# A change to a kernel

A Trainium2 kernel in Tile. Each change is traced through the code before it is run; then its result is given, and at the end why.

## The inputs

From the reference program:

~~~python
D_MODEL = 1024
BATCH = 1
SEQ = 512
DEPTH = 1
DEC_BATCH = 1
DEC_SEQ = 512
PAST_LEN = 128
D_RNN = 1280
LRU_BLOCKS = 16
LRU_BW = D_RNN // LRU_BLOCKS
LRU_C = 8.0
LRU_CONV = 4
ATT_GROUPS = ((128, 1), (512, 4), (2048, 16))
N_GROUPS = len(ATT_GROUPS)
HEADS_PER_GROUP = 8
HEAD_DIM = 64
ATT_COLS = N_GROUPS * HEADS_PER_GROUP * HEAD_DIM
ATT_OUT = HEADS_PER_GROUP * HEAD_DIM
ROT_DIM = HEAD_DIM // 4
ROPE_THETA = 500000.0
D_FF = 3 * D_MODEL
FFN_CONV = 3
EPS = 1e-6
NEG = -1e30
IN_COLS = 2 * D_RNN + 3 * ATT_COLS + 2 * D_MODEL
kernel_name = 'hybrid_rglru_dilated_attn_encoder'
_drawn_inputs = setup_inputs
def setup_inputs(seed: int = 0) -> dict:
    key = jax.random.key(seed)
    ks = jax.random.split(key, 24)
    f32 = jnp.float32
    nrm = lambda k, s, sc: jax.random.normal(k, s, f32) * sc
    u = jax.random.uniform(ks[9], (DEPTH, 2, D_RNN), f32, minval=0.9, maxval=0.999)
    a0 = u ** (1.0 / LRU_C)
    lam = jnp.log(a0) - jnp.log1p(-a0)
    return {
        'x_prompt': nrm(ks[0], (BATCH, SEQ, D_MODEL), 1.0),
        'x_sample': nrm(ks[1], (DEC_BATCH, DEC_SEQ, D_MODEL), 1.0),
        'norm1_g': 1.0 + nrm(ks[2], (DEPTH, D_MODEL), 0.02),
        'w_in': nrm(ks[3], (DEPTH, D_MODEL, IN_COLS), D_MODEL ** -0.5),
        'lru_conv_w': nrm(ks[4], (DEPTH, LRU_CONV, D_RNN), LRU_CONV ** -0.5),
        'lru_conv_b': nrm(ks[5], (DEPTH, D_RNN), 0.02),
        'lru_wa': nrm(ks[6], (DEPTH, 2, LRU_BLOCKS, LRU_BW, LRU_BW), LRU_BW ** -0.5),
        'lru_ba': nrm(ks[7], (DEPTH, 2, D_RNN), 0.02),
        'lru_wx': nrm(ks[8], (DEPTH, 2, LRU_BLOCKS, LRU_BW, LRU_BW), LRU_BW ** -0.5),
        'lru_bx': nrm(ks[10], (DEPTH, 2, D_RNN), 0.02),
        'lru_lambda': lam,
        'w_lru_out': nrm(ks[11], (DEPTH, D_RNN, D_MODEL), D_RNN ** -0.5),
        'q_norm_g': 1.0 + nrm(ks[12], (DEPTH, N_GROUPS, HEAD_DIM), 0.02),
        'k_norm_g': 1.0 + nrm(ks[13], (DEPTH, N_GROUPS, HEAD_DIM), 0.02),
        'w_att_out': nrm(ks[14], (DEPTH, ATT_OUT, D_MODEL), ATT_OUT ** -0.5),
        'w_o': nrm(ks[15], (DEPTH, D_MODEL, D_MODEL), D_MODEL ** -0.5),
        'norm2_g': 1.0 + nrm(ks[16], (DEPTH, D_MODEL), 0.02),
        'w_up': nrm(ks[17], (DEPTH, D_MODEL, 2 * D_FF), D_MODEL ** -0.5),
        'ffn_conv_w': nrm(ks[18], (DEPTH, FFN_CONV, D_FF), FFN_CONV ** -0.5),
        'ffn_conv_b': nrm(ks[19], (DEPTH, D_FF), 0.02),
        'w_down': nrm(ks[20], (DEPTH, D_FF, D_MODEL), D_FF ** -0.5),
    }
def setup_inputs(seed=0):
    import zlib
    import numpy as np
    out = dict(_drawn_inputs(seed))
    spreads = {}
    factors = {'norm1_g': 5.418,
     'lru_ba': 21.409,
     'lru_bx': 8.0,
     'q_norm_g': 8.0,
     'k_norm_g': 8.0,
     'norm2_g': 14.489,
     'ffn_conv_b': 21.005}
    for name, (base, spread) in spreads.items():
        noise = np.random.default_rng([zlib.crc32(name.encode()), seed]).standard_normal(out[name].shape)
        drawn = base * np.exp(spread * noise) if base else spread * noise
        out[name] = __import__('jax').numpy.asarray(drawn.astype(out[name].dtype))
    for name, factor in factors.items():
        out[name] = (out[name] * factor).astype(out[name].dtype)
    return out
~~~

## The kernel

This version passes the check below. Parts that the changes do not touch are left out, as marked.

~~~python
from collections import deque
from contextlib import ExitStack
import numpy as np
import concourse.bass as bass
import concourse.tile as tile
from concourse import mybir
from concourse._compat import with_exitstack
from concourse.masks import make_identity
F32 = mybir.dt.float32
F32R = mybir.dt.float32r
AF = mybir.ActivationFunctionType
ALU = mybir.AluOpType
AX = mybir.AxisListType
PSUM = bass.MemoryType.PSUM
DRAM = bass.MemoryType.DRAM
D = 1024
T = 1024
S = 512
RNN = 1280
NB = 16
BW = 80
HD = 64
FF = 3072
KD = D // 128
KR = RNN // 128
NF = FF // 128
EPS = 1e-6
# ... lines 28 to 32 left out
O_ORDER = ((0, 0), (0, 1), (1, 0), (1, 1))
CONST_COLS = 768 + 12 * 32
def shape_consts():
# ... lines 36 to 39 left out
    k = np.arange(128)[None, :]
    g1 = np.abs(p - k) <= 64
    g2 = (p - k) % 4 == 0
    masks = [np.where(m, 0.0, NEG).astype(np.float32) for m in (band, edge, g1, g2)]
    inv = np.float32(THETA) ** (-np.arange(0, ROT, 2, dtype=np.float32) / np.float32(ROT))
    inv = inv.astype(np.float32)
    row = np.arange(128)
    toks = [128 * i + row for i in range(4)]
    toks += [(64 + 128 * i + row) % S for i in range(4)]
    toks += [4 * row + a for a in range(4)]
    tabs = []
    for t in toks:
        ang = (t.astype(np.float32)[:, None] * inv[None, :]).astype(np.float32)
        cs, sn = np.cos(ang).astype(np.float32), np.sin(ang).astype(np.float32)
        tabs += [cs, cs, -sn, sn]
    return np.ascontiguousarray(np.concatenate(masks + tabs, axis=1))
class Stream:
    def __init__(self, specs, load, split, cap, bufs):
        self.specs, self.load, self.split, self.cap, self.bufs = specs, load, split, cap, bufs
# ... lines 59 to 72 stand in the diff
                return
            self.live[ring] += 1
            self.out[self.ns] = self.split(self.specs[self.ns], self.raw.pop(self.ns))
            self.ns += 1
            self.loads()
    def take(self, n):
        if self.ns < self.nu + n:
            self.adv(self.nu + n - self.ns)
        assert self.ns >= self.nu + n
        r = [self.out.pop(self.nu + i) for i in range(n)]
        self.nu += n
        return r
    def open_ring(self, ring):
        self.live[ring] = 0
    def done(self, ring, n):
        self.live[ring] -= n
@with_exitstack
def layer_kernel(ctx: ExitStack, tc: tile.TileContext, xs_in, norm1_g, w_in, conv_w, conv_b, lru_wa, lru_ba,
                 lru_wx, lru_bx, lru_lam, w_lru_out, q_g, k_g, w_att_out, w_o, norm2_g, w_up, fconv_w, fconv_b,
                 w_down, cst, outs):
    nc = tc.nc
    V, A, G, PE, SP = nc.vector, nc.scalar, nc.gpsimd, nc.tensor, nc.sync
    act = nc.scalar.activation
    ctx.enter_context(tc.manual_schedule())
    def open_pool(name, side="left", **kw):
        cm = tc.tile_pool(name=name, bufs=1, side=side, reuse_waits="tile", **kw)
        return cm, cm.__enter__()
    def close(*cms):
        for cm in cms:
            cm.__exit__(None, None, None)
    dram = ctx.enter_context(tc.tile_pool(name="dram", bufs=1, space=DRAM))
    xc_d = dram.tile([RNN, T], F32, name="xc_d")
    h_d = dram.tile([RNN, T], F32, name="h_d")
    y_d = dram.tile([RNN, S], F32, name="y_d")
# ... lines 107 to 112 stand in the diff
    vff = const.tile([128, 96], F32, name="vff")
    srs = [const.tile([128, 2], F32, name=f"sr{i}") for i in range(2)]
    N1, CB, CW, N2 = 0, 8, 18, 58
    def mm3(ps, wh, wl, rh, rl, n, ks=None):
        ks = range(n) if ks is None else ks
        for k in ks:
            a, b = wh(k), rh(k)
            PE.matmul(out=ps, lhsT=a, rhs=b, start=(k == 0), stop=False)
            PE.matmul(out=ps, lhsT=a, rhs=rl(k), start=False, stop=False)
            PE.matmul(out=ps, lhsT=wl(k), rhs=b, start=False, stop=(k == n - 1))
    cm_x, xp = open_pool("xnT")
    xh = xp.tile([128, KD, T + 64], F32R, name="xh")
    xl = xp.tile([128, KD, T + 64], F32R, name="xl")
    cm_ps, ps0 = open_pool("ps0", space=PSUM)
    cm_rp, rpad = open_pool("rpad", side="right")
    rpad.tile([128, 56], F32, name="rpad")
    cm_sa, sa = open_pool("slabs_a", side="right")
    ring_pool = {"a": sa}
    def col_slabs(w, c0, nk):
        out = []
        for k in range(0, nk, 4):
            e = min(nk, k + 4)
            out.append(("a", w[0, 128 * k:128 * e, c0:c0 + 128].rearrange("(k p) n -> p k n", p=128), e - k))
        return out
    def row_slab(w, k, c0, ring="a"):
        return (ring, w[0, 128 * k:128 * k + 128, c0:c0 + 512], 0)
    steps1 = [("L", 0), ("L", 1), ("L", 2)]
    for c in range(3, KR):
        steps1 += [("G", c - 3), ("L", c)]
    steps1 += [("G", c) for c in range(KR - 3, 16)]
    specs = []
    for t, c in steps1:
        specs += col_slabs(w_in, C_LRU + 128 * c if t == "L" else C_GA + 128 * c, KD)
    for i in range(9):
        base = (C_V, C_K, C_Q)[i % 3] + 512 * (i // 3)
        specs += [row_slab(w_in, k, base, "ab"[i % 2]) for k in range(KD)]
    for c in range(KR):
        specs += col_slabs(w_in, C_GATE + 128 * c, KD)
    for b in range(2):
        for c in range(KD):
# ... lines 153 to 190 stand in the diff
    later = []
    def defer(n, fn):
        later.append((now[0] + n, fn))
    def tick():
        now[0] += 1
        due = [x for x in later if x[0] <= now[0]]
        later[:] = [x for x in later if x[0] > now[0]]
        for _, fn in due:
            fn()
    cm_xi, xi = open_pool("xin", side="right")
    xt = []
    for t in range(8):
        x_t = xi.tile([128, D], F32, name=f"xt{t}")
        xt.append(x_t)
    def load_x(t):
        src = xs_in[t // 4]
        SP.dma_start(out=xt[t], in_=src[0, 128 * (t % 4):128 * (t % 4) + 128, :])
    raw128 = xi.tile([66, 128], F32, name="raw128")
# ... lines 209 to 212 left out
    SP.dma_start(out=raw128[N1:N1 + 8], in_=norm1_g[0].rearrange("(c p) -> c p", p=128))
    ws.loads()
    SP.dma_start(out=raw128[CB:CB + 10], in_=conv_b[0].rearrange("(c p) -> c p", p=128))
    SP.dma_start(out=raw128[CW:CW + 40], in_=conv_w[0].rearrange("j (c p) -> (j c) p", p=128))
    SP.dma_start(out=raw128[N2:N2 + 8], in_=norm2_g[0].rearrange("(c p) -> c p", p=128))
    for t in range(4, 8):
        load_x(t)
    SP.dma_start(out=raw80[0:32], in_=lru_ba[0].rearrange("d (n p) -> (d n) p", p=BW))
    SP.dma_start(out=raw80[32:64], in_=lru_bx[0].rearrange("d (n p) -> (d n) p", p=BW))
    SP.dma_start(out=raw80[64:96], in_=lru_lam[0].rearrange("d (n p) -> (d n) p", p=BW))
    SP.dma_start(out=rawff[0:72], in_=fconv_w[0].rearrange("j (c p) -> (j c) p", p=128))
    SP.dma_start(out=rawff[72:96], in_=fconv_b[0].rearrange("(c p) -> c p", p=128))
    make_identity(nc, ident)
    def rms_tile(pool, x_t, dst, eng):
        junk = dst
        if dst is x_t:
            junk = pool.tile([128, D], F32, tag="junk", bufs=1, name="junk")
        sr = srs[0]
        srs.reverse()
        ss, rs = sr[:, 0:1], sr[:, 1:2]
        act(out=junk, in_=x_t, func=AF.Square, accum_out=ss)
        G.tensor_scalar(out=ss, in0=ss, scalar1=1.0 / D, scalar2=EPS, op0=ALU.mult, op1=ALU.add)
        G.tensor_tensor(out=rs, in0=ss, in1=mhalf[:, 0:1], op=ALU.pow)
        if eng is G:
            G.tensor_scalar(out=dst, in0=x_t, scalar1=rs, scalar2=1.0, op0=ALU.mult, op1=ALU.mult)
        else:
            V.tensor_scalar(out=dst, in0=x_t, scalar1=rs, scalar2=None, op0=ALU.mult)
    mhalf = const.tile([128, 8], F32, name="mhalf")
    V.memset(mhalf, -0.5)
    def transpose_block(pst, tiles, k):
        for i in range(4):
            PE.transpose(out=pst[:, 128 * i:128 * i + 128], in_=tiles[i][:, 128 * k:128 * k + 128], identity=ident)
    def tev(pst, gcol, hi, lo):
        act(out=hi, in_=pst, func=AF.Copy, scale=gcol)
        V.scalar_tensor_tensor(out=lo, in0=pst, scalar=gcol, in1=hi, op0=ALU.mult, op1=ALU.subtract)
    def norm_T(b, k):
        pst = ps0.tile([128, 512], F32, tag="t", bufs=4, name="pst")
        transpose_block(pst, xt[4 * b:4 * b + 4], k)
        sl = slice(S * b, S * b + S)
        tev(pst, v128[:, N1 + k:N1 + k + 1], xh[:, k, sl], xl[:, k, sl])
    v80 = const.tile([BW, 96], F32, name="v80")
    def vec_transposes():
        pw = ps0.tile([128, 2, 128], F32, tag="t", bufs=4, name="pw")
        PE.transpose(out=pw[0:BW, 0, 0:96], in_=raw80, identity=ident[0:96, 0:96])
        PE.transpose(out=pw[:, 1, 0:96], in_=rawff, identity=ident[0:96, 0:96])
        V.tensor_copy(out=v80, in_=pw[0:BW, 0, 0:96])
        V.tensor_copy(out=vff, in_=pw[:, 1, 0:96])
    def lru_consts():
        V.tensor_scalar(out=hb, in0=v80[:, 0:64], scalar1=0.5, scalar2=None, op0=ALU.mult)
        lam = v80[:, 64:96]
        tmp = lp.tile([BW, T], F32, tag="w", bufs=3, name="tmp")
        neg, z, r, w = (tmp[:, 32 * i:32 * i + 32] for i in range(4))
        V.tensor_scalar(out=neg, in0=lam, scalar1=-1.0, scalar2=None, op0=ALU.mult)
        V.tensor_tensor(out=z, in0=lam, in1=neg, op=ALU.min)
        V.tensor_scalar(out=neg, in0=neg, scalar1=0.0, scalar2=None, op0=ALU.max)
        act(out=z, in_=z, func=AF.Exp)
        V.tensor_scalar(out=r, in0=z, scalar1=2.0, scalar2=None, op0=ALU.add)
        V.reciprocal(out=r, in_=r)
        V.tensor_tensor(out=z, in0=z, in1=r, op=ALU.mult)
        V.tensor_tensor(out=w, in0=z, in1=z, op=ALU.mult)
        V.tensor_scalar(out=r, in0=w, scalar1=1.0 / 17, scalar2=1.0 / 15, op0=ALU.mult, op1=ALU.add)
# ... lines 274 to 276 left out
        V.tensor_tensor(out=z, in0=z, in1=r, op=ALU.mult)
        V.scalar_tensor_tensor(out=z, in0=z, scalar=2.0, in1=neg, op0=ALU.mult, op1=ALU.add)
        V.tensor_scalar(out=s4, in0=z, scalar1=-4.0, scalar2=None, op0=ALU.mult)
        V.tensor_scalar(out=s2, in0=z, scalar1=-2.0, scalar2=None, op0=ALU.mult)
# ... lines 281 to 298 left out
        SP.dma_start(out=xc8, in_=xc_d[BW * n:BW * n + BW])
# ... lines 300 to 309 left out
    def lru_prep(n):
        b = blk[n]
        x1 = lp.tile([120, T], F32R, tag="x1", bufs=2, name="x1")
        x2 = lp.tile([120, T], F32R, tag="x2", bufs=2, name="x2")
        xlo = lp.tile([BW, T], F32R, tag="xlo", bufs=1, name="xlo")
        A.copy(out=x1[0:BW], in_=b["xc"])
        G.tensor_scalar(out=x2[0:BW], in0=b["xc"], scalar1=1.0, scalar2=1.0, op0=ALU.mult, op1=ALU.mult)
        V.tensor_tensor(out=xlo, in0=b["xc"], in1=x1[0:BW], op=ALU.subtract)
        G.dma_start(out=x1[80:120], in_=xlo[0:40])
        G.dma_start(out=x2[80:120], in_=xlo[40:80])
# ... lines 320 to 322 left out
        V.tensor_copy(out=w1, in_=b["rw"])
        V.tensor_copy(out=wt, in_=b["rw2"])
        V.scalar_tensor_tensor(out=w2, in0=wt, scalar=nmask, in1=b["rw2"], op0=ALU.mult, op1=ALU.add)
        b.update(w1=w1, w2=w2, x1=x1, x2=x2, a={}, w={}, u={})
    def lru_dir(n, d):
        b = blk[n]
        col = 16 * d + n
        th = {}
        for q, nm in ((0, "thr"), (1, "thi")):
# ... lines 332 to 337 left out
            pf = ps[0:BW].rearrange("p b t -> p (b t)")
# ... lines 339 to 346 left out
        V.scalar_tensor_tensor(out=u, in0=th["thi"], scalar=1.0, in1=b["xc"], op0=ALU.add, op1=ALU.mult)
        V.scalar_tensor_tensor(out=u, in0=a, scalar=1.0, in1=u, op0=ALU.add, op1=ALU.mult)
        b["a"][d], b["w"][d], b["u"][d] = a, w, u
    def lru_scan(n):
# ... lines 351 to 353 left out
        hh = []
# ... lines 355 to 366 left out
        V.tensor_tensor(out=hh[0], in0=hh[0], in1=hh[1], op=ALU.add)
        SP.dma_start(out=h_d[BW * n:BW * n + BW], in_=hh[0])
# ... lines 369 to 385 left out
        lru_work.append((0, lambda n=n: lru_second(n)))
# ... lines 387 to 429 left out
    V.tensor_copy(out=xh[:, :, T:T + 64], in_=xh[:, :, 0:64])
    V.tensor_copy(out=xl[:, :, T:T + 64], in_=xl[:, :, 0:64])
# ... lines 432 to 439 left out
    s2 = lp.tile([BW, 32], F32, name="s2")
# ... lines 441 to 449 left out
    cm_ps, ps1 = open_pool("ps1", space=PSUM)
    for s, (typ, c) in enumerate(steps1):
        if s < 2:
            continue
        slabs = ws.take(2)
        ps = ps1.tile([128, 2, 512], F32, tag="m", bufs=2, name="ps")
# ... lines 456 to 475 left out
    cm_ps, ps2 = open_pool("ps2", space=PSUM)
# ... lines 477 to 479 left out
    lo_eng[0] = G
# ... lines 481 to 483 left out
    SP.dma_start(out=msk, in_=cst[:, 0:768])
    SP.dma_start(out=rope, in_=cst[:, 768:CONST_COLS].rearrange("p (t c r) -> p t c r", t=12, c=2))
    SP.dma_start(out=gains[:, 0:3], in_=q_g[0].partition_broadcast(128))
    SP.dma_start(out=gains[:, 3:6], in_=k_g[0].partition_broadcast(128))
    def qk_norm(ps, gi, ri, isq):
        sq = ap.tile([128, 512], F32, tag="sq", bufs=1, name="sq")
        act(out=sq, in_=ps, func=AF.Square)
        ss = ap.tile([128, 8], F32, tag="ss", bufs=2, name="ss")
        rs = ap.tile([128, 8], F32, tag="rs", bufs=2, name="rs")
        V.tensor_reduce(out=ss, in_=sq.rearrange("p (h d) -> p h d", d=HD), axis=AX.X, op=ALU.add)
        G.tensor_scalar(out=ss, in0=ss, scalar1=1.0 / HD, scalar2=EPS, op0=ALU.mult, op1=ALU.add)
        G.tensor_tensor(out=rs, in0=ss, in1=mhalf, op=ALU.pow)
        kn = ap.tile([128, 8, HD], F32, tag="kn", bufs=2, name="kn")
        def scale():
# ... lines 498 to 516 left out
        V.tensor_copy(out=t, in_=pt)
# ... lines 518 to 523 left out
    def add_units(g, qi, qT, keys, mask):
        tl = Unit()
        tl.g, tl.qi, tl.o = g, qi, None
        tl.num = None
        w = 128 * len(keys)
        nh = 512 // w
        for i in range(8 // nh):
            u = Unit()
            h0 = 2 * nh * (i // 2) + i % 2
# ... lines 533 to 535 left out
    def emit_scores(us):
        for u in us:
            u.sp = ps2.tile([128, 512], F32, tag="s", bufs=2, name="sp")
        nk = len(us[0].keys)
        for i in range(len(us[0].heads)):
            for j in range(nk):
                c0 = (i * nk + j) * 128
                for u in us:
                    h, kk = u.heads[i], u.keys[j]
# ... lines 545 to 547 left out
    def emit_qk(u):
# ... lines 549 to 551 left out
        h0 = u.heads[0]
        p = ap.tile([128, nh, u.w], F32, tag="p", bufs=4, name="p")
        V.tensor_tensor(out=p, in0=sp.rearrange("p (h k) -> p h k", h=nh),
                        in1=u.mask.rearrange("p (o k) -> p o k", o=1).to_broadcast([128, nh, u.w]), op=ALU.add)
        mx = u.t.num[:, 512 + h0:512 + h0 + 2 * nh - 1:2]
        V.tensor_reduce(out=mx, in_=p, axis=AX.X, op=ALU.max)
        nm = ap.tile([128, nh], F32, tag="nm", bufs=4, name="nm")
        V.tensor_scalar(out=nm, in0=mx, scalar1=-0.125, scalar2=None, op0=ALU.mult)
        for i in range(nh):
            act(out=p[:, i], in_=p[:, i], func=AF.Exp, scale=0.125, bias=nm[:, i:i + 1],
                accum_out=u.t.num[:, 520 + h0 + 2 * i:521 + h0 + 2 * i])
# ... lines 563 to 569 left out
        V.tensor_copy(out=u.pT, in_=pt)
    ndone = {}
    def emit_pv(u):
        tl = u.t
        if u.first:
            tl.o = ps2.tile([128, 512], F32, tag="o", bufs=1, name="o")
        nk = len(u.keys)
# ... lines 577 to 580 left out
        if u.last:
            A.copy(out=tl.num[:, 0:512], in_=tl.o)
            dst = num_d[tl.g]
# ... lines 584 to 596 left out
    def slot_qk():
# ... lines 598 to 600 left out
        new = [units.popleft(), units.popleft()]
# ... lines 602 to 624 left out
    def pend_T():
        while pend and pend[0][0] <= step[0]:
            _, kn, isq, gg, tt = pend.popleft()
            tT = to_T(kn, isq)
            if not isq:
                kt[gg, tt] = tT
            elif gg == 0:
                ks = [tt, (tt + 1) % 8]
                add_units(0, tt, tT, [(kt[0, x], vt[0, x]) for x in ks], masks["edge" if tt % 4 == 3 else "band"])
            else:
                add_units(gg, tt, tT, [(kt[gg, tt], vt[gg, tt])], masks[gg])
    for ci in range(9):
        g, typ = ci // 3, "vkq"[ci % 3]
        sl8 = ws.take(8)
        order = [7, 0, 1, 2, 3, 4, 5, 6] if (g == 0 and typ == "q") else list(range(8))
        for t in order:
            cols = lhs_cols(g, t, typ == "q")
            ps = ps2.tile([128, 512], F32, tag="proj", bufs=3, name="ps")
            ws.adv(1)
            for hlf in range(2):
                for k in range(4 * hlf, 4 * hlf + 4):
                    hi, lo = sl8[k]
                    a, b = xh[:, k, cols], xl[:, k, cols]
                    PE.matmul(out=ps, lhsT=a, rhs=hi, start=(k == 0), stop=False)
                    PE.matmul(out=ps, lhsT=a, rhs=lo, start=False, stop=False)
                    PE.matmul(out=ps, lhsT=b, rhs=hi, start=False, stop=(k == KD - 1))
                    if ci == 8 and t == order[-1]:
                        ws.done("a", 1)
                        ws.adv(1)
                    if k % 4 == 0:
                        new = slot_qk()
# ... lines 656 to 659 left out
                slot_pt(new)
                tick()
            if typ == "v":
                v_t = ap.tile([128, 512], F32, tag="v", bufs=8, name="v_t")
                A.copy(out=v_t, in_=ps)
                vt[g, t] = v_t
            else:
                if g == 0:
                    ri = (4 if typ == "q" else 0) + t % 4
                else:
                    ri = 8 + t % 4
                kn = qk_norm(ps, g if typ == "q" else 3 + g, ri, typ == "q")
                pend.append((step[0] + 2, kn, typ == "q", g, t))
            step[0] += 1
        if ci < 8:
            ws.done("ab"[ci % 2], 8)
    close(cm_sb)
    cm_3, p3 = open_pool("p3")
    cm_y, yp, oh, ol = None, None, None, None
    held = {}
    yh, yl = {}, {}
    def y_split(c, src):
        yh[c] = yp.tile([128, S], F32R, tag="yh", bufs=KR, name="yh")
        yl[c] = yp.tile([128, S], F32R, tag="yl", bufs=KR, name="yl")
        A.copy(out=yh[c], in_=src)
        V.tensor_tensor(out=yl[c], in0=src, in1=yh[c], op=ALU.subtract)
    def comb_load(t):
        cg = []
        for g in range(3):
            c = p3.tile([128, 528], F32, tag="cg", bufs=6, name="cg")
            SP.dma_start(out=c, in_=num_d[g][128 * t:128 * t + 128, :])
# ... lines 691 to 699 stand in the diff
            V.tensor_tensor(out=d[:, g], in0=cg[g][:, 512:520], in1=m, op=ALU.subtract)
        act(out=d, in_=d, func=AF.Exp, scale=0.125)
        for g in range(3):
            V.tensor_tensor(out=e[:, g], in0=cg[g][:, 520:528], in1=d[:, g], op=ALU.mult)
        V.tensor_tensor(out=m, in0=e[:, 0], in1=e[:, 1], op=ALU.add)
        V.tensor_tensor(out=m, in0=m, in1=e[:, 2], op=ALU.add)
        V.reciprocal(out=m, in_=m)
        for g in range(3):
            V.tensor_tensor(out=d[:, g], in0=d[:, g], in1=m, op=ALU.mult)
            cv = cg[g][:, 0:512].rearrange("p (h c) -> p h c", c=HD)
            V.tensor_tensor(out=cv, in0=cv, in1=d[:, g].rearrange("p (h o) -> p h o", o=1).to_broadcast([128, 8, HD]),
                            op=ALU.mult)
        G.tensor_tensor(out=cg[0][:, 0:512], in0=cg[0][:, 0:512], in1=cg[1][:, 0:512], op=ALU.add)
        G.tensor_tensor(out=cg[0][:, 0:512], in0=cg[0][:, 0:512], in1=cg[2][:, 0:512], op=ALU.add)
        if t >= 4:
            defer(1, lambda: SP.dma_start(out=o_d[128 * (t - 4):128 * (t - 4) + 128, :], in_=cg[0][:, 0:512]))
        else:
            defer(1, lambda: o_transpose(t, cg[0], ps2, "tr"))
    def o_transpose(t, src, pool, tag):
        pt = pool.tile([128, 4, 128], F32, tag=tag, bufs=2 if tag == "tr" else 4, name="pt")
        for j in range(4):
            PE.transpose(out=pt[:, j], in_=src[:, 128 * j:128 * j + 128], identity=ident)
        tl = slice(128 * (t % 4), 128 * (t % 4) + 128)
        A.copy(out=oT["h"][:, :, tl], in_=pt)
        V.tensor_tensor(out=oT["l"][:, :, tl], in0=pt, in1=oT["h"][:, :, tl], op=ALU.subtract)
    def new_oT():
        oT["h"] = op_.tile([128, 4, S], F32R, tag="oh", bufs=1, name="oh")
        oT["l"] = op_.tile([128, 4, S], F32R, tag="ol", bufs=1, name="ol")
    oT = {}
    hts = {}
    def h_load(c):
        for b in range(2):
            t = p3.tile([128, S], F32, tag="hT", bufs=5, name="hT")
            SP.dma_start(out=t, in_=h_d[128 * c:128 * c + 128, S * b:S * b + S])
# ... lines 734 to 736 left out
    for c in range(KR):
        if c == ATT_DONE:
            assert not (units or infl or infl2 or pend)
            close(cm_a)
            cm_y, yp = open_pool("y", side="right")
            cm_o, op_ = open_pool("oT", side="right")
            new_oT()
            for cc in list(held):
                y_split(cc, held.pop(cc))
        slabs = ws.take(2)
        for b in range(2):
            ps = ps2.tile([128, 512], F32, tag="proj", bufs=3, name="ps")
            sl = slice(S * b, S * b + S)
            for ks in (range(1), range(1, 3), range(3, 8)):
                mm3(ps, wcol(slabs, 0), wcol(slabs, 1), lambda k: xh[:, k, sl], lambda k: xl[:, k, sl], KD, ks)
                if ks[0] == 0:
                    new = slot_qk()
                elif ks[0] == 1:
# ... lines 755 to 757 left out
            slot_pt(new)
            if b == 1:
                ws.done("a", 2)
# ... lines 761 to 764 left out
                    defer(3, lambda t=c - 2, cg=cg: combine(t, cg))
            tick()
            ws.adv(1)
            hT = hts.pop((c, b))
            if b == 0 and c < ATT_DONE:
                gl = p3.tile([128, S], F32, tag="yhold", bufs=ATT_DONE, name="yhold")
            else:
                gl = p3.tile([128, S], F32, tag="gl", bufs=2, name="gl")
            act(out=gl, in_=ps, func=AF.Gelu_apprx_tanh)
            V.tensor_tensor(out=gl, in0=hT, in1=gl, op=ALU.mult)
            if b == 1:
                defer(1, lambda c=c, gl=gl: SP.dma_start(out=y_d[128 * c:128 * c + 128, :], in_=gl))
            elif c < ATT_DONE:
                held[c] = gl
            else:
                y_split(c, gl)
        step[0] += 1
    while later:
# ... lines 783 to 799 stand in the diff
            t = mp.tile([128, S], F32, tag=nm, bufs=2, name=nm)
            SP.dma_start(out=t, in_=sg_d[D * i + 128 * c:D * i + 128 * c + 128, S * b:S * b + S])
            ths[b, c, i] = t
    mix = {}
    def mix_tile(b, c):
        wa = ws.take(3)
        ps = ps3.tile([128, 2, 512], F32, tag="m", bufs=2, name="ps")
        mm3(ps[:, 0], wcol(wa, 0), wcol(wa, 1), lambda k: yh[k], lambda k: yl[k], KR)
        ws.done("a", 3)
        ws.adv(2)
        wb = ws.take(1)
        mm3(ps[:, 1], wcol(wb, 0), wcol(wb, 1), lambda k: oT["h"][:, k], lambda k: oT["l"][:, k], 4)
        ws.done("a", 1)
        ws.adv(2)
# ... lines 814 to 821 stand in the diff
        act(out=mh, in_=ta, func=AF.Copy, scale=0.5)
        V.scalar_tensor_tensor(out=ml, in0=ta, scalar=0.5, in1=mh, op0=ALU.mult, op1=ALU.subtract)
# ... lines 824 to 868 stand in the diff
        if 1 <= n <= KR:
            y_split(n - 1, ystage.pop(n - 1))
        if n < KR:
            ystage[n] = mp.tile([128, S], F32, tag="yst", bufs=2, name="yst")
            SP.dma_start(out=ystage[n], in_=y_d[128 * n:128 * n + 128, :])
        if n < 4:
            ostage[n] = mp.tile([128, S], F32, tag="ost", bufs=2, name="ost")
            SP.dma_start(out=ostage[n], in_=o_d[128 * n:128 * n + 128, :])
        if 1 <= n <= 4:
# ... lines 878 to 992 stand in the diff
_OUTS = [((1, 512, 1024), 'float32'), ((1, 512, 1024), 'float32')]
def kernel(**inputs):
    import numpy as _np
    import concourse.bacc as _bacc
    import concourse.tile as _tile
    from concourse import mybir as _mybir
    from concourse.bass_utils import run_bass_kernel_spmd as _run
    nc = _bacc.Bacc("TRN2", target_bir_lowering=False, num_devices=1)
    arrays, args = {}, []
    def add(name, a):
        arrays[name] = a
        args.append(nc.dram_tensor(name, a.shape, _mybir.dt.from_np(a.dtype), kind="ExternalInput").ap())
    for name in _INS:
        add(f"in_{name}_dram", _np.ascontiguousarray(inputs[name]))
    add("in_shape_consts_dram", shape_consts())
    outs = []
    for i, (shape, dtype) in enumerate(_OUTS):
        dt = _mybir.dt.from_np(_np.dtype(dtype))
        outs.append(nc.dram_tensor(f"out_{i}_dram", shape, dt, kind="ExternalOutput").ap())
    with _tile.TileContext(nc) as tc:
        layer_kernel(tc, args[:2], *args[2:], outs)
    r = _run(nc, [arrays], core_ids=[0])
    return tuple(r.results[0][f"out_{i}_dram"] for i in range(len(_OUTS)))
~~~

## The check

Each version is built for the chip and then run in the instruction-level simulator with its race detector on. The run must end, and the outputs must be finite and agree with the reference within bounds. A version can fail by a data race, a semaphore race, a deadlock, NaN or inf, wrong values, a read of memory that it has not written, or a refusal by the build. The simulator fills memory that was never written with NaN and refuses most reads of bytes that still belong to an earlier tile. Tile gives a tile its slot at its first write; tiles of one tag take their slots in the order in which the code first writes them, while other ready work may be reordered; a deadlock over slots is found when the kernel is built. The race detector takes semaphore waits and drains, with what follows from them, as order. Queue order serves between TensorE's matmuls and transposes, except in the row-tile case below; on another engine it does not order a compute instruction's write after an earlier compute instruction's read, whatever the distance. It also counts as data races, when nothing orders them, two engines on one PSUM bank and 32-partition quadrant, reads included; two matmuls from different row tiles of one tiling mode into one bank and quadrant; and two Pool instructions in which different Q7 cores both read or both write the same 16 partitions, the cores being counted from each operand's start partition. A wait on an engine's compute instruction covers its earlier compute instructions. Most reads of SBUF or PSUM bytes last written under another tensor's name are refused, padding included.

## Change 1, to the kernel above

~~~diff
--- before.py
+++ after.py
@@ -59,14 +59,15 @@
         self.raw, self.out = {}, {}
         self.nl = self.ns = self.nu = 0
         self.live = {}
+        self.limit = len(specs)
     def loads(self):
-        while self.nl < min(len(self.specs), self.ns + self.cap):
+        while self.nl < min(self.limit, self.ns + self.cap):
             self.raw[self.nl] = self.load(self.specs[self.nl])
             self.nl += 1
     def adv(self, n):
         self.loads()
         for _ in range(n):
-            if self.ns == len(self.specs):
+            if self.ns == self.limit:
                 return
             ring = self.specs[self.ns][0]
             if self.live.get(ring) in (None, self.bufs[ring]):
@@ -107,6 +108,8 @@
     sg_d = dram.tile([2 * D, T], F32, name="sg_d")
     num_d = [dram.tile([T, 528], F32, name=f"num_d{g}") for g in range(3)]
     o_d = dram.tile([S, 512], F32, name="o_d")
+    acc_d = dram.tile([T, D], F32, name="acc_d")
+    f_d = dram.tile([FF, T], F32, name="f_d")
     const = ctx.enter_context(tc.tile_pool(name="const", bufs=1, reuse_waits="tile"))
     ident = const.tile([128, 128], F32, name="ident")
     v128 = const.tile([128, 66], F32, name="v128")
@@ -153,38 +156,78 @@
             specs += col_slabs(w_lru_out, 128 * c, KR) + col_slabs(w_att_out, 128 * c, 4)
         for kq, hlf in O_ORDER:
             specs += [row_slab(w_o, k, 512 * hlf) for k in range(4 * kq, 4 * kq + 4)]
-    def up_specs(f):
-        return col_slabs(w_up, 128 * f, KD) + col_slabs(w_up, FF + 128 * f, KD)
-    def down_specs(f):
-        return [row_slab(w_down, f + j, 512 * h) for j in range(2) for h in range(2)]
-    ffn_order = [("u", 0)]
-    for f in range(1, NF - 3, 2):
-        ffn_order += [("u", f), ("u", f + 1), ("d", f - 1)]
-    ffn_order += [("u", NF - 3), ("u", NF - 2), ("u", NF - 1), ("d", NF - 4), ("d", NF - 2)]
-    for t, f in ffn_order:
-        specs += up_specs(f) if t == "u" else down_specs(f)
+    EARLY = 3
+    for f in range(EARLY):
+        specs += col_slabs(w_up, 128 * f, KD)
+    for f in range(NF):
+        if f >= EARLY:
+            specs += [("a", ("up", f, "A11"), 0), ("a", ("up", f, "A12"), 0)]
+        specs += [("a", ("up", f, nm), 0) for nm in ("S2", "S1", "S3", "S4", "A22")]
+    for f in range(0, NF, 2):
+        specs += [row_slab(w_down, f + j, 512 * h) for j in range(2) for h in range(2)]
     hi_eng, lo_eng = ["dve"], [G]
     def wload(spec):
-        r = sa.tile([128, 512], F32, tag="raw", bufs=3, name="raw")
         _, src, nk = spec
+        if isinstance(src, tuple):
+            return up_load(*src[1:])
+        r = sa.tile([128, 512], F32, tag="raw", bufs=4, name="raw")
         if nk:
             SP.dma_start(out=r[:, 0:128 * nk].rearrange("p (k n) -> p k n", n=128), in_=src)
         else:
             SP.dma_start(out=r, in_=src)
         return r
-    def wsplit(spec, r):
-        ring, _, nk = spec
-        n = 128 * nk if nk else 512
+    def split_to(ring, r, n=512):
         hi = ring_pool[ring].tile([128, 512], F32R, tag="hi", bufs=8, name="hi")
         lo = ring_pool[ring].tile([128, 512], F32R, tag="lo", bufs=8, name="lo")
         if hi_eng[0] == "dve":
             V.tensor_copy(out=hi[:, 0:n], in_=r[:, 0:n])
         else:
             A.copy(out=hi[:, 0:n], in_=r[:, 0:n])
-        lo_eng[0].tensor_tensor(out=lo[:, 0:n], in0=r[:, 0:n], in1=hi[:, 0:n], op=ALU.subtract)
+        e = lo_eng[0]
+        lo_eng.append(lo_eng.pop(0))
+        e.tensor_tensor(out=lo[:, 0:n], in0=r[:, 0:n], in1=hi[:, 0:n], op=ALU.subtract)
         return hi, lo
+    def wsplit(spec, r):
+        ring, src, nk = spec
+        if isinstance(src, tuple):
+            return up_split(*src[1:])
+        return split_to(ring, r, 128 * nk if nk else 512)
+    upw = {}
+    def up_load(f, nm):
+        def get(key, col, k0, pool, tag, bufs):
+            r = pool.tile([128, 512], F32, tag=tag, bufs=bufs, name=tag)
+            SP.dma_start(out=r.rearrange("p (k n) -> p k n", n=128),
+                         in_=w_up[0, 512 * k0:512 * k0 + 512, col:col + 128].rearrange("(k p) n -> p k n", p=128))
+            upw[f, key] = r
+        early = f < EARLY
+        if nm == ("S2" if early else "A11"):
+            get("A11", 128 * f, 0, sa, "raw", 4)
+        if nm == ("S2" if early else "A12"):
+            get("A12", 128 * f, 1, sa, "raw", 4)
+            get("A21", FF + 128 * f, 0, up_pool[0], "r21", 1)
+            get("A22", FF + 128 * f, 1, up_pool[0], "r22", 2)
+    def up_split(f, nm):
+        w = lambda key: upw[f, key]
+        add = lambda out, x, y, op: V.tensor_tensor(out=out, in0=x, in1=y, op=op)
+        if nm == ("S2" if f < EARLY else "A12"):
+            upw[f, "S1"] = up_pool[0].tile([128, 512], F32, tag="s1", bufs=1, name="s1")
+            upw[f, "S2"] = up_pool[0].tile([128, 512], F32, tag="s2", bufs=1, name="s2")
+            add(w("S1"), w("A21"), w("A22"), ALU.add)
+            add(w("S2"), w("S1"), w("A11"), ALU.subtract)
+        out = split_to("a", w(nm))
+        if nm == "S2":
+            add(w("A21"), w("A11"), w("A21"), ALU.subtract)
+            upw[f, "S3"] = w("A21")
+            add(w("A12"), w("A12"), w("S2"), ALU.subtract)
+            upw[f, "S4"] = w("A12")
+        if nm == "A22":
+            for key in [x for x in upw if x[0] == f]:
+                del upw[key]
+        return out
+    up_pool = [None]
     ws = Stream(specs, wload, wsplit, 3, {"a": 8, "b": 8})
     ws.open_ring("a")
+    ws.limit = specs.index(("a", ("up", 0, "S2"), 0))
     def wcol(slabs, j):
         return lambda k: slabs[k // 4][j][:, 128 * (k % 4):128 * (k % 4) + 128]
     now = [0]
@@ -691,9 +734,9 @@
             cg.append(c)
         return cg
     def combine(t, cg):
-        d = p3.tile([128, 3, 8], F32, tag="cd", bufs=2, name="cd")
-        e = p3.tile([128, 3, 8], F32, tag="ce", bufs=2, name="ce")
-        m = p3.tile([128, 8], F32, tag="cm", bufs=2, name="cm")
+        d = p3.tile([128, 3, 8], F32, tag="cd", bufs=1, name="cd")
+        e = p3.tile([128, 3, 8], F32, tag="ce", bufs=1, name="ce")
+        m = p3.tile([128, 8], F32, tag="cm", bufs=1, name="cm")
         V.tensor_tensor(out=m, in0=cg[0][:, 512:520], in1=cg[1][:, 512:520], op=ALU.max)
         V.tensor_tensor(out=m, in0=m, in1=cg[2][:, 512:520], op=ALU.max)
         for g in range(3):
@@ -783,17 +826,20 @@
         tick()
     close(cm_3, cm_x, cm_ps)
     cm_ps, ps3 = open_pool("ps3", space=PSUM)
-    cm_acc0, acp0 = open_pool("acc0")
     cm_x20, x20p = open_pool("x2T0")
+    cm_acc, acp = open_pool("acc")
+    cm_mb, mbp = open_pool("mixb")
     cm_m, mp = open_pool("mix")
     acc = {}
     x2 = {}
-    def load_acc(b, pool):
+    def load_acc(b):
         for i in range(4):
-            acc[4 * b + i] = pool.tile([128, D], F32, name=f"acc{4 * b + i}")
+            acc[4 * b + i] = acp.tile([128, D], F32, tag=f"acc{i}", bufs=1, name="acc")
             SP.dma_start(out=acc[4 * b + i], in_=xs_in[b][0, 128 * i:128 * i + 128, :])
-    def new_x2(b, pool):
-        x2[b] = (pool.tile([128, KD, S], F32R, name=f"x2h{b}"), pool.tile([128, KD, S], F32R, name=f"x2l{b}"))
+    def store_acc(t):
+        SP.dma_start(out=acc_d[128 * t:128 * t + 128, :], in_=acc[t])
+    def half_pair(pool, nm, **kw):
+        return tuple(pool.tile([128, 4, S], F32R, name=nm, tag=nm + hl, bufs=1) for hl in "hl")
     ths = {}
     def th_load(b, c):
         for i, nm in enumerate(("tha", "thb")):
@@ -814,8 +860,8 @@
         if c + 1 < KD:
             th_load(b, c + 1)
         ta, tb = ths.pop((b, c, 0)), ths.pop((b, c, 1))
-        mh = mp.tile([128, S], F32R, tag=f"mh{c}", bufs=1, name="mh")
-        ml = mp.tile([128, S], F32R, tag=f"ml{c}", bufs=1, name="ml")
+        mh = mbp.tile([128, S], F32R, tag=f"mh{c}", bufs=1, name="mh")
+        ml = mbp.tile([128, S], F32R, tag=f"ml{c}", bufs=1, name="ml")
         V.scalar_tensor_tensor(out=ta, in0=ta, scalar=1.0, in1=ps[:, 0], op0=ALU.add, op1=ALU.mult)
         V.scalar_tensor_tensor(out=tb, in0=tb, scalar=1.0, in1=ps[:, 1], op0=ALU.add, op1=ALU.mult)
         V.tensor_tensor(out=ta, in0=ta, in1=tb, op=ALU.add)
@@ -824,45 +870,49 @@
         mix[c] = (mh, ml)
     xst = {}
     def norm2_tile(t):
-        x_t = mp.tile([128, D], F32, tag="x2s", bufs=3, name="x2s")
+        x_t = mp.tile([128, D], F32, tag="x2s", bufs=2, name="x2s")
         rms_tile(mp, acc[t], x_t, G)
         xst[t] = x_t
     def norm2_T(t):
         x_t = xst.pop(t)
-        h, l = x2[t // 4]
         tl = slice(128 * (t % 4), 128 * (t % 4) + 128)
         for kk in range(0, KD, 4):
+            h, l = x2["B11" if kk == 0 else "B21"]
             pst = ps3.tile([128, 4, 128], F32, tag="t", bufs=4, name="pst")
             for j in range(4):
                 PE.transpose(out=pst[:, j], in_=x_t[:, 128 * (kk + j):128 * (kk + j) + 128], identity=ident)
             gb = v128[:, N2 + kk:N2 + kk + 4].rearrange("p (k o) -> p k o", o=1).to_broadcast([128, 4, 128])
             tmp = mp.tile([128, 4, 128], F32, tag="x2g", bufs=2, name="x2g")
             V.tensor_tensor(out=tmp, in0=pst, in1=gb, op=ALU.mult)
-            A.copy(out=h[:, kk:kk + 4, tl], in_=tmp)
-            V.tensor_tensor(out=l[:, kk:kk + 4, tl], in0=tmp, in1=h[:, kk:kk + 4, tl], op=ALU.subtract)
-    def o_phase(b, hook):
-        for n, (kq, hlf) in enumerate(O_ORDER):
+            A.copy(out=h[:, :, tl], in_=tmp)
+            V.tensor_tensor(out=l[:, :, tl], in0=tmp, in1=h[:, :, tl], op=ALU.subtract)
+    def o_group(t, kq, hlf, w4, free=False):
+        tl = slice(128 * (t % 4), 128 * (t % 4) + 128)
+        cl = slice(512 * hlf, 512 * hlf + 512)
+        ps = ps3.tile([128, 512], F32, tag="t", bufs=4, name="pso")
+        for k in range(4):
+            mh, ml = mix[4 * kq + k]
+            PE.matmul(out=ps, lhsT=mh[:, tl], rhs=w4[k][0], start=(k == 0), stop=False)
+            PE.matmul(out=ps, lhsT=mh[:, tl], rhs=w4[k][1], start=False, stop=False)
+            PE.matmul(out=ps, lhsT=ml[:, tl], rhs=w4[k][0], start=False, stop=(k == 3))
+            if free:
+                ws.done("a", 1)
+                ws.adv(1)
+        V.tensor_tensor(out=acc[t][:, cl], in0=acc[t][:, cl], in1=ps, op=ALU.add)
+    def o_phase(b, hook, orders):
+        for n, (kq, hlf) in enumerate(orders):
             w4 = ws.take(4)
-            cl = slice(512 * hlf, 512 * hlf + 512)
             for i in range(4):
-                t = 4 * b + i
-                tl = slice(128 * i, 128 * i + 128)
-                ps = ps3.tile([128, 512], F32, tag="t", bufs=4, name="pso")
-                for k in range(4):
-                    mh, ml = mix[4 * kq + k]
-                    PE.matmul(out=ps, lhsT=mh[:, tl], rhs=w4[k][0], start=(k == 0), stop=False)
-                    PE.matmul(out=ps, lhsT=mh[:, tl], rhs=w4[k][1], start=False, stop=False)
-                    PE.matmul(out=ps, lhsT=ml[:, tl], rhs=w4[k][0], start=False, stop=(k == 3))
-                V.tensor_tensor(out=acc[t][:, cl], in0=acc[t][:, cl], in1=ps, op=ALU.add)
+                o_group(4 * b + i, kq, hlf, w4)
                 ws.adv(1)
                 hook(4 * n + i, i if n == 3 else None)
             ws.done("a", 4)
     th_load(0, 0)
-    load_acc(0, acp0)
+    load_acc(0)
     ws.adv(8)
     for c in range(KD):
         mix_tile(0, c)
-    new_x2(0, x20p)
+    x2["B11"], x2["B21"] = half_pair(x20p, "B11"), half_pair(x20p, "B21")
     ystage, ostage = {}, {}
     new_oT()
     def hook0(n, i):
@@ -878,115 +928,209 @@
             o_transpose(n - 1, ostage.pop(n - 1), ps3, "t")
         if i is not None:
             norm2_tile(i)
+            store_acc(i)
             if i >= 2:
                 norm2_T(i - 2)
-    o_phase(0, hook0)
+    o_phase(0, hook0, O_ORDER)
     th_load(1, 0)
     for c in range(KD):
         mix_tile(1, c)
         if c < 2:
             norm2_T(2 + c)
-    close(cm_o, cm_y)
-    cm_x21, x21p = open_pool("x2T1", side="right")
-    new_x2(1, x21p)
-    cm_acc1, acp1 = open_pool("acc1", side="right")
-    load_acc(1, acp1)
-    def hook1(n, i):
-        if i is not None:
-            norm2_tile(4 + i)
-            if i >= 2:
-                norm2_T(4 + i - 2)
-    o_phase(1, hook1)
-    hT = {}
-    fst = {}
-    def up_mm(ps, b, slabs, ks=None):
-        mm3(ps, wcol(slabs, 0), wcol(slabs, 1), lambda k: x2[b][0][:, k], lambda k: x2[b][1][:, k], KD, ks)
-    def gate_conv(f, ps):
+        if c == 3:
+            load_acc(1)
+    close(cm_o, cm_y, cm_m)
+    cm_b, bp = open_pool("x2T1", side="right")
+    BN = ("T2", "T1", "T3", "B22", "T4")
+    for nm in BN:
+        x2[nm] = half_pair(bp, nm)
+    cm_st, st = open_pool("st", side="right")
+    def norm2_own(t):
+        store_acc(t)
+        junk = ps3.tile([128, D], F32, tag="m", bufs=2, name="junk")
+        sr = srs[0]
+        srs.reverse()
+        ss, rs = sr[:, 0:1], sr[:, 1:2]
+        act(out=junk, in_=acc[t], func=AF.Square, accum_out=ss)
+        G.tensor_scalar(out=ss, in0=ss, scalar1=1.0 / D, scalar2=EPS, op0=ALU.mult, op1=ALU.add)
+        G.tensor_tensor(out=rs, in0=ss, in1=mhalf[:, 0:1], op=ALU.pow)
+        V.tensor_scalar(out=acc[t], in0=acc[t], scalar1=rs, scalar2=None, op0=ALU.mult)
+    def sums_T(i, pst):
+        x_t = acc[4 + i]
+        tl = slice(128 * i, 128 * i + 128)
+        for k in range(KD):
+            PE.transpose(out=pst[:, k // 4, 128 * (k % 4):128 * (k % 4) + 128], in_=x_t[:, 128 * k:128 * k + 128],
+                         identity=ident)
+        new = lambda nm: st.tile([128, 4, 128], F32, tag="s", bufs=3, name=nm)
+        b12, b22, t = new("b12"), new("b22"), new("t")
+        for k, dst in ((0, b12), (1, b22)):
+            gb = v128[:, N2 + 4 * k:N2 + 4 * k + 4].rearrange("p (k o) -> p k o", o=1).to_broadcast([128, 4, 128])
+            V.tensor_tensor(out=dst, in0=pst[:, k].rearrange("p (k t) -> p k t", t=128), in1=gb, op=ALU.mult)
+        tt = lambda eng, out, x, y, op: eng.tensor_tensor(out=out, in0=x, in1=y, op=op)
+        def put(nm, src, eng):
+            h, l = x2[nm]
+            A.copy(out=h[:, :, tl], in_=src)
+            return lambda: tt(eng, l[:, :, tl], src, h[:, :, tl], ALU.subtract)
+        old = lambda nm, j: x2[nm][j][:, :, tl]
+        lo22 = put("B22", b22, G)
+        tt(V, t, b12, old("B11", 0), ALU.subtract)
+        tt(V, t, t, old("B11", 1), ALU.subtract)
+        lo22()
+        lo1 = put("T1", t, V)
+        tt(G, b12, b22, b12, ALU.subtract)
+        lo3 = put("T3", b12, G)
+        lo3()
+        tt(V, b22, b22, t, ALU.subtract)
+        lo1()
+        lo2 = put("T2", b22, V)
+        tt(V, t, old("B21", 0), b22, ALU.subtract)
+        lo2()
+        tt(V, t, t, old("B21", 1), ALU.add)
+        put("T4", t, G)()
+    def sums_o(i):
+        sums_T(i, ps3.tile([128, 2, 512], F32, tag="m", bufs=2, name="pst"))
+    o_phase(1, lambda n, i: None, O_ORDER[0:2])
+    lo_eng[:] = [V, G]
+    h0, h1 = ws.take(4), None
+    for n, (i, hlf) in enumerate(((0, 0), (1, 0), (0, 1), (1, 1), (2, 0), (2, 1), (3, 0), (3, 1))):
+        if n == 2:
+            h1 = ws.take(4)
+        o_group(4 + i, 1, hlf, h1 if hlf else h0, n >= 6)
+        if n < 6:
+            ws.adv(2)
+        if hlf:
+            norm2_own(4 + i)
+        if n in (5, 7):
+            sums_o((n - 5) // 2)
+    close(cm_mb, cm_ps)
+    cm_ps, ps4 = open_pool("ps4", space=PSUM)
+    cm_f, fp = open_pool("ffn")
+    up_pool[0] = fp
+    ws.limit = len(specs)
+    g0s, p1 = {}, {}
+    def prod(ps, slab, op, start, free=True):
+        wh, wl = slab
+        bh, bl = x2[op]
+        for k in range(4):
+            a = wh[:, 128 * k:128 * k + 128]
+            kw = dict(skip_group_check=True)
+            PE.matmul(out=ps, lhsT=a, rhs=bh[:, k], start=(start and k == 0), stop=False, **kw)
+            PE.matmul(out=ps, lhsT=a, rhs=bl[:, k], start=False, stop=False, **kw)
+            PE.matmul(out=ps, lhsT=wl[:, 128 * k:128 * k + 128], rhs=bh[:, k], start=False, stop=(k == 3), **kw)
+        if free:
+            ws.done("a", 1)
+            ws.adv(1)
+    bank = lambda nm: ps4.tile([128, 512], F32, tag=nm, bufs=2, name="pf" + nm)
+    row = lambda nm, bufs=1: fp.tile([128, S], F32, tag=nm, bufs=bufs, name=nm)
+    def batch0(f):
+        pa, pb = bank("A"), bank("B")
+        prod(pa, ws.take(1)[0], "B11", True)
+        p1[f] = row("p1", EARLY)
+        A.copy(out=p1[f], in_=pa)
+        prod(pb, ws.take(1)[0], "B21", True)
+        g0s[f] = row("g0", EARLY)
+        V.tensor_tensor(out=g0s[f], in0=p1[f], in1=pb, op=ALU.add)
+        return pa
+    def rest(f, pa):
+        early = pa is None
+        if early:
+            pa = bank("A")
+        pc = bank("C")
+        u2, p5, g1 = row("u2"), row("p5"), row("g1")
+        prod(pa, ws.take(1)[0], "T2", early)
+        if early:
+            V.tensor_tensor(out=u2, in0=p1[f], in1=pa, op=ALU.add)
+        else:
+            A.copy(out=u2, in_=pa)
+        prod(pc, ws.take(1)[0], "T1", True)
+        if early:
+            V.tensor_tensor(out=p5, in0=p1[f], in1=pc, op=ALU.add)
+        else:
+            A.copy(out=p5, in_=pc)
+        prod(pa, ws.take(1)[0], "T3", False)
+        V.tensor_tensor(out=p5, in0=p5, in1=pa, op=ALU.add)
+        prod(pc, ws.take(1)[0], "B22", False)
+        V.tensor_tensor(out=g1, in0=u2, in1=pc, op=ALU.add)
         w = lambda j: vff[:, 24 * j + f:24 * j + f + 1]
-        gc = fp.tile([128, 2, S], F32, tag="gc", bufs=2, name="gc")
-        act(out=gc, in_=ps, func=AF.Identity, scale=w(1), bias=vff[:, 72 + f:73 + f])
-        V.scalar_tensor_tensor(out=gc[:, :, 1:S], in0=ps[:, :, 0:S - 1], scalar=w(0), in1=gc[:, :, 1:S],
-                               op0=ALU.mult, op1=ALU.add)
-        V.scalar_tensor_tensor(out=gc[:, :, 0:S - 1], in0=ps[:, :, 1:S], scalar=w(2), in1=gc[:, :, 0:S - 1],
-                               op0=ALU.mult, op1=ALU.add)
+        gc = fp.tile([128, 2, S], F32, tag="gc", bufs=1, name="gc")
+        for b, g in enumerate((g0s.pop(f), g1)):
+            act(out=gc[:, b], in_=g, func=AF.Identity, scale=w(1), bias=vff[:, 72 + f:73 + f])
+            V.scalar_tensor_tensor(out=gc[:, b, 1:S], in0=g[:, 0:S - 1], scalar=w(0), in1=gc[:, b, 1:S],
+                                   op0=ALU.mult, op1=ALU.add)
+            V.scalar_tensor_tensor(out=gc[:, b, 0:S - 1], in0=g[:, 1:S], scalar=w(2), in1=gc[:, b, 0:S - 1],
+                                   op0=ALU.mult, op1=ALU.add)
         act(out=gc, in_=gc, func=AF.Gelu_apprx_tanh)
-        return gc
-    def h_out(f, gc, ps):
-        V.tensor_tensor(out=gc, in0=gc, in1=ps, op=ALU.mult)
-        hh = fp.tile([128, T], F32R, tag="hh", bufs=4, name="hh")
-        hl = fp.tile([128, T], F32R, tag="hl", bufs=4, name="hl")
-        gf = gc.rearrange("p b t -> p (b t)")
-        A.copy(out=hh, in_=gf)
+        prod(pa, ws.take(1)[0], "T4", False)
+        V.tensor_tensor(out=gc[:, 1], in0=gc[:, 1], in1=p5, op=ALU.mult)
+        if early:
+            V.tensor_tensor(out=p5, in0=p1[f], in1=pa, op=ALU.add)
+            V.tensor_tensor(out=gc[:, 0], in0=gc[:, 0], in1=p5, op=ALU.mult)
+        else:
+            V.tensor_tensor(out=gc[:, 0], in0=gc[:, 0], in1=pa, op=ALU.mult)
+        SP.dma_start(out=f_d[128 * f:128 * f + 128, :], in_=gc.rearrange("p b t -> p (b t)"))
+        p1.pop(f)
+    def sums_f(i):
+        sums_T(i, ps4.tile([128, 2, 512], F32, tag="t", bufs=1, name="pst"))
+    hraw, hT = {}, {}
+    def h_fetch(f):
+        t = acp.tile([128, T], F32, tag=f"acc{f % 4}", bufs=1, name="hraw")
+        SP.dma_start(out=t, in_=f_d[128 * f:128 * f + 128, :])
+        hraw[f] = t
+    def h_pair(f, engs):
+        nm = "B11" if f % 4 == 0 else "B21"
+        hh, hl = (x20p.tile([128, 2, T], F32R, name="hp", tag=nm + x, bufs=1) for x in "hl")
+        for j in range(2):
+            r = hraw.pop(f + j)
+            A.copy(out=hh[:, j], in_=r)
+            engs[j].tensor_tensor(out=hl[:, j], in0=r, in1=hh[:, j], op=ALU.subtract)
         hT[f] = (hh, hl)
-        return lambda: V.tensor_tensor(out=hl, in0=gf, in1=hh, op=ALU.subtract)
-    def up(f, hold=False):
-        for j in range(2):
-            slabs = ws.take(2)
-            ps = ps3.tile([128, 2, 512], F32, tag="m", bufs=2, name="ps")
-            for b in range(2):
-                up_mm(ps[:, b], b, slabs)
-            ws.done("a", 2)
-            ws.adv(2)
-            if j == 0:
-                gc = gate_conv(f, ps)
-            elif hold:
-                return lambda: h_out(f, gc, ps)
-            else:
-                h_out(f, gc, ps)()
-    def down(f, post=None, held=None):
+    batch0(0)
+    sums_f(2)
+    batch0(1)
+    sums_f(3)
+    batch0(2)
+    close(cm_st)
+    lo_eng[:] = [G]
+    for f in range(NF):
+        if f == NF - 1:
+            for j in range(4):
+                h_fetch(j)
+        pa = None if f < EARLY else batch0(f)
+        if f == NF - 1:
+            h_pair(0, (V, G))
+        rest(f, pa)
+    close(cm_f, cm_b, cm_ps)
+    cm_ps, ps5 = open_pool("ps5", space=PSUM)
+    cm_d, dp = open_pool("accd")
+    for t in range(8):
+        acc[t] = dp.tile([128, D], F32, name=f"accd{t}")
+        SP.dma_start(out=acc[t], in_=acc_d[128 * t:128 * t + 128, :])
+    for f in range(0, NF, 2):
         w4 = ws.take(4)
-        tiles = [hT.pop(f), hT.pop(f + 1)]
+        hh, hl = hT.pop(f)
         for t in range(8):
             tl = slice(128 * t, 128 * t + 128)
             for hlf in range(2):
-                ps = ps3.tile([128, 512], F32, tag="t", bufs=4, name="psd")
+                ps = ps5.tile([128, 512], F32, tag="t", bufs=8, name="psd")
                 cl = slice(512 * hlf, 512 * hlf + 512)
                 for i in range(2):
-                    a, w = tiles[i], w4[2 * i + hlf]
-                    PE.matmul(out=ps, lhsT=a[0][:, tl], rhs=w[0], start=(i == 0), stop=False)
-                    PE.matmul(out=ps, lhsT=a[0][:, tl], rhs=w[1], start=False, stop=False)
-                    PE.matmul(out=ps, lhsT=a[1][:, tl], rhs=w[0], start=False, stop=(i == 1))
+                    w = w4[2 * i + hlf]
+                    PE.matmul(out=ps, lhsT=hh[:, i, tl], rhs=w[0], start=(i == 0), stop=False)
+                    PE.matmul(out=ps, lhsT=hh[:, i, tl], rhs=w[1], start=False, stop=False)
+                    PE.matmul(out=ps, lhsT=hl[:, i, tl], rhs=w[0], start=False, stop=(i == 1))
                 V.tensor_tensor(out=acc[t][:, cl], in0=acc[t][:, cl], in1=ps, op=ALU.add)
-                if post:
-                    post(t, hlf)
-            if held and t == 0:
-                lo = held()
-            if held and t == 3:
-                lo()
+                if f == NF - 2:
+                    SP.dma_start(out=outs[t // 4][0, 128 * (t % 4):128 * (t % 4) + 128, cl], in_=acc[t][:, cl])
+            if t == 0 and f + 5 < NF:
+                for j in (4, 5):
+                    h_fetch(f + j)
+            if t == 1 and f + 2 < NF:
+                h_pair(f + 2, (V, G))
             if t in (2, 4, 6):
                 ws.adv(1)
         ws.done("a", 4)
         ws.adv(2)
-    def post_f(t, hlf):
-        cl = slice(512 * hlf, 512 * hlf + 512)
-        SP.dma_start(out=outs[t // 4][0, 128 * (t % 4):128 * (t % 4) + 128, cl], in_=acc[t][:, cl])
-    s4_ = ws.take(4)
-    psg = ps3.tile([128, 2, 512], F32, tag="m", bufs=2, name="ps")
-    psv = ps3.tile([128, 2, 512], F32, tag="m", bufs=2, name="ps")
-    up_mm(psg[:, 0], 0, s4_[0:2])
-    norm2_T(6)
-    up_mm(psv[:, 0], 0, s4_[2:4], range(4))
-    norm2_T(7)
-    up_mm(psv[:, 0], 0, s4_[2:4], range(4, 8))
-    ws.adv(4)
-    close(cm_m)
-    cm_f, fp = open_pool("ffn")
-    up_mm(psg[:, 1], 1, s4_[0:2])
-    gc0 = gate_conv(0, psg)
-    up_mm(psv[:, 1], 1, s4_[2:4])
-    ws.done("a", 4)
-    ws.adv(4)
-    h_out(0, gc0, psv)()
-    held_out = None
-    for i, (typ, f) in enumerate(ffn_order):
-        if i == 0:
-            continue
-        if typ == "u":
-            held_out = up(f, ffn_order[i + 1][0] == "d")
-        else:
-            down(f, post_f if f == NF - 2 else None, held_out)
-            held_out = None
-    close(cm_f, cm_acc1, cm_x21, cm_x20, cm_acc0, cm_sa, cm_rp, cm_ps)
+    close(cm_d, cm_acc, cm_x20, cm_sa, cm_rp, cm_ps)
 _INS = ['x_prompt', 'x_sample', 'norm1_g', 'w_in', 'lru_conv_w', 'lru_conv_b', 'lru_wa', 'lru_ba', 'lru_wx', 'lru_bx',
         'lru_lambda', 'w_lru_out', 'q_norm_g', 'k_norm_g', 'w_att_out', 'w_o', 'norm2_g', 'w_up', 'ffn_conv_w',
         'ffn_conv_b', 'w_down']
~~~

### Trace

1. Hunks in order:
- Stream gains `limit`.
- DRAM tiles `acc_d` and `f_d` are added.
- The specs become early gate slabs, `("up", f, nm)` entries and down slabs. `raw` goes from 3 to 4 bufs, `lo_eng` rotates, and `up_load`/`up_split` use tags raw, r21, r22, s1, s2.
- `cd`/`ce`/`cm` go from 2 to 1 buf.
- Pools become x2T0, acc (tags acc0..3), mixb and mix. x2 becomes half pairs, and `x2s` goes from 3 to 2 bufs.
- `o_group` is split out. `norm2_own` and `sums_T` are added; `sums_T` writes T1, T2, T3, T4 and B22.
- FFN: ps4 banks A, B, C (2 each) plus t (2 banks), and pool ffn.
- Down: ps5 with 8 banks and pool accd; h comes back from `f_d` through the acc and x20 slots.

2. Algebra. Does the seven-product form give the right sums? S1=A21+A22, S2=S1-A11, S3=A11-A21, S4=A12-S2. `sums_T` gives T1=B12-B11, T3=B22-B12, T2=B22-T1, T4=B21-T2.
- Late f: `pa` holds P1, then T2 makes it U2=P1+P6, copied to `u2`. `pc`=P5 is copied to `p5`. `pa` += S3·T3 gives U3, and `p5`=U3+P5 is value batch 1. `pc` += S4·B22, so `g1`=U2+P5+P3 is gate batch 1. `pa` += A22·T4 is value batch 0, the sign absorbed by T4=B21-T2.
- Early f: `pa` starts at P6, and `p1` is added into `u2`, into `p5` and into the last `p5`. Same sums.
- Spec order S2, S1, S3, S4, A22 meets operands T2, T1, T3, B22, T4. Gate and value meet their own batch in `gc[:, b]`. The values agree.

3. PSUM bits. `prod` sets start only on its first matmul. Later products into `pa` and `pc` use start=False on the same bank, whose bits are set over all 512 columns. The Trainium skill says a matmul without the first flag accumulates where the bit is set, and that engine reads leave the bits alone. No other group starts in that bank while it is live, so accumulation holds. ps4 takes 2+2+2+2=8 banks, ps3 4+4=8, ps5 8.

4. Raw and up slots. A load of spec i is issued after the split of i-3.
- Late f: A11 0, A12 1, S2 2, S1 3, S3 4, S4 5, A22 6, A11' 7, A12' 8. Load 8 follows split 5. r21 (1 buf) was last read at split 4. r22 has 2 bufs, and A22 is live until split 6. raw A11 ends at split 2 and A12 at split 5, so 4 bufs suffice. s1/s2 are rewritten at split 8, after splits 3 and 2.
- Early f: S2' is index 5, loaded after split 2. r21 is read in that split, and 3 of 4 raw are live.
- Transition f=2 to 3: A12' is index 6, loaded after split 3. Free.
- `ws.limit` holds these loads back until `up_pool[0] = fp`.

5. Ring a. `h0` 4 and `h1` 4 fill 8. `take(4)` for `h1` can split exactly 4 with `h0` live, so the assert holds. `h0` is last used at n=6 and `h1` at n=7, matching `free` at n >= 6. Main loop: 2+5 takes per late f, 2 per early `batch0` and 5 per early `rest`, matching the specs. Down: `w4[2 * i + hlf]` matches the j,h order.

6. `x2s` with 2 bufs: does `norm2_tile(2)` lock up, since `norm2_T(0)`, the last reader of tile 0, comes after it? The first write of tile 2 is the Square on ScalarE, which waits for the PE transposes of tile 0. Those need only tile 0 (already written by Pool) and a ps3 "t" slot, released by VectorE adds emitted earlier. Nothing ahead of them in the PE order waits on that Square, and ready work on other engines may go ahead of a blocked first write. At i=3 the Square waits for `norm2_T(1)`; its two pst slots wait at most for VectorE multiplies of `norm2_T(0)`, which have two x2g tiles. The ScalarE copies of T(0) stand before the i=3 Square. No cycle exists unless allocation follows one global program order, which the stated rules do not say.

7. Space after mixb.
- x2T0 32768, acc 16384, mixb 32768, slabs 40960, x2T1 81920, st 6144: 210944.
- Const shown, padded to 32: ident 512, v128 288, vff 384, srs 64, mhalf 32, v80 384 = 1664. rpad 224. Total 212832 against about 208 KiB. It just fits if no further const tile stands in the omitted lines.
- ffn is 6+6+6+4+2+2+2+4=32 KiB, replacing mixb exactly, so the total is the same.
- Mix phase: slabs 40, y 40, oT 16, x20 32, acc 16, mixb 32, mix 8+8+4+4+4=28: 204 KiB plus 1888 bytes. It fits, and a third x2s would not.
- The attention-phase total cannot be formed; ATT_DONE and its tiles are left out.

8. First writes and DRAM reads. `acc_d` rows 0-3 are stored in `hook0`, rows 4-7 in `norm2_own` before the in-place scale. `load_acc(1)` at c == 3 comes after the last reads of acc 0-3. accd reads all eight stored rows. `f_d` row blocks 0..3 are fetched at f=23, already written. In down, f=0 fetches 4,5 into acc0,1, whose `hraw` 0,1 were popped by `h_pair(0)`; f=18 fetches 22,23; f=20 calls `h_pair(22)`. `h_pair(0)` takes the B11 slots after `batch0(23)`, the last B11 reader; `h_pair(2)` takes B21. Sizes match: 2·1024 = 4·512.

9. Legality. Pool touches only SBUF (b12, b22, t, half pairs, hp). The PSUM `junk` is fp32, written by ScalarE. Each VectorE op has at most one PSUM input. In `sums_T` the rewrites of b22, and of t once T1 is put, follow their copies and lo subtractions in code order, while b12 is rewritten before its copy, with Tile tracking each tile. `cd`/`ce`/`cm` live only within one `combine` call, so one buffer delays but does not corrupt. Pool closes follow last-in-first-out per side.

10. Weighing: no fault is certain on the printed lines. The riskiest items are the thin space margin and the `x2s` order. The riskiest new access, the write of `x2s` tile 2, is closed by the PE transposes of `norm2_T(0)`, which depend on nothing behind that write. `specs.index` compares access patterns with tuples; its behaviour is not shown. The forecast is a pass, with a build-time slot deadlock or space refusal as the residue.

Verdict before the run: it passes the check (chance of passing: 75 in 100).

### Result

The version passed the check. It also gave the right result on a Trainium2 chip.

## Why change 1 passed

A near version deadlocked:

~~~text
DeadlockException: Deadlock detected!
Tile hi_15363 (needed by I-15365, InstTensorCopy from kernel.py::185) is waiting for a slot of tag 'hi' (without tag= or offset=, a tile's tag is its name) of pool 'slabs_a' (bufs=8); all of that tag's slots are held by hi_15065, hi_15095, hi_15114, hi_15133, hi_15152, hi_15179, hi_15271, hi_15309.
Tile accd_15199 (needed by I-15200, InstDMACopy from kernel.py::1107) is waiting for a slot of tag 'accd' (without tag= or offset=, a tile's tag is its name) of pool 'accd' (bufs=1); all of that tag's slots are held by accd_15197.
[cut]
~~~

From that version to this one:

~~~diff
--- before.py
+++ after.py
@@ -1104,5 +1104,5 @@
     cm_d, dp = open_pool("accd")
     for t in range(8):
-        acc[t] = dp.tile([128, D], F32, name="accd")
+        acc[t] = dp.tile([128, D], F32, name=f"accd{t}")
         SP.dma_start(out=acc[t], in_=acc_d[128 * t:128 * t + 128, :])
     for f in range(0, NF, 2):
~~~

The place that the near version broke is the reload of the eight output accumulators. `acc[t] = dp.tile([128, D], F32, name=f"accd{t}")` gives no tag, and the message states the rule: "without tag= or offset=, a tile's tag is its name". `open_pool` sets `bufs=1`, so eight names make eight tags with one slot each. All eight tiles must be live together: every `f` of the down loop adds into each `acc[t]`, until the last pass at `f == NF - 2`. They need 8 × 4096 bytes, 32 KiB, beside 40 KiB of slabs, 16 of acc and 32 of x2T0, so they fit.

The near version differs only there, with `name="accd"`. Its eight tiles share one slot. The message shows accd_15199, needed by InstDMACopy I-15200, waiting while accd_15197 holds it. The holder is released only after its last use, in the last pass, but the first pass already needs the second tile for its add at `t` = 1. The wait for hi_15363, with all eight `hi` slots held, is likely a consequence: matmuls stop once the `psd` banks wait for adds that need accd, so slabs are not freed. The message is cut and does not show that chain. The build stopped, so nothing reached a chip.

The trace in hindsight. The forecast was right, but no step examined the line that the near version breaks. Step 8 says "accd reads all eight stored rows" and stops there: it does not ask how many slots eight live tiles get, and step 7 leaves the accd phase unsummed. Step 10 names `x2s` tile 2 instead. The figure 212832, the 32 KiB of ffn, the 204 KiB mix phase and the raw, r21 and r22 slot counts all recount. The pass settles step 6's doubt about allocation order, step 7's unseen const tiles and attention-phase total, and step 10's `specs.index` comparison. Steps 6 and 7 rested partly on builder behaviour or left-out lines.

To carry over. When a change allocates several tiles in a loop from a pool with `bufs=1` and all must stay live, check that each has its own tag, or its own name where no tag is given, or that the tile call itself passes enough `bufs`: a tile without a tag takes its name as tag, and without `bufs` on the call one tag means one slot.
